# A change to a kernel

A Trainium2 kernel in raw Bass. Each change is traced through the code before it is run; then its result is given, and at the end why.

## The inputs

From the reference program:

~~~python
D_MODEL = 1024
BATCH = 1
SEQ = 1024
DEPTH = 1
N_META = 16
HGRN_HEAD_V = 128
HGRN_WIDTH = D_MODEL // 2
HGRN_HEADS = HGRN_WIDTH // HGRN_HEAD_V
HGRN_EXPAND = 128
HGRN_KDIM = HGRN_HEADS * HGRN_EXPAND
CHUNK = 64
POOL_WINDOWS = (2, 4, 8, 16)
POOL_GROUPS = len(POOL_WINDOWS)
POOL_WIDTH = D_MODEL // 2
POOL_GROUP_DIM = POOL_WIDTH // POOL_GROUPS
D_FF = 2816
CONV_WIDTH = 3
EPS = 1e-6
LOG_FLOOR = 1e-30
SPLITS = (HGRN_KDIM, HGRN_KDIM, HGRN_WIDTH, HGRN_WIDTH, POOL_WIDTH, D_MODEL, D_MODEL)
IN_COLS = sum(SPLITS)
ATT_HEADS = 8
ATT_KV_HEADS = 2
ATT_HEAD_DIM = 64
ATT_GROUP = ATT_HEADS // ATT_KV_HEADS
WINDOW = 128
BLOCK = 128
ML_HEADS = 4
ML_HEAD_DIM = 128
ML_CHUNK = 64
CONV_WIDTH_2 = 4
MEM_LEN = 256
X_HEADS = 4
X_HEAD_DIM = 128
N_GROUPS = 4
EXPERTS_PER_GROUP = 8
N_EXPERTS = N_GROUPS * EXPERTS_PER_GROUP
TOP_K = 2
D_EXPERT = 512
MOE_BLOCK = 128
ATT_Q = ATT_HEADS * ATT_HEAD_DIM
ATT_KV = ATT_KV_HEADS * ATT_HEAD_DIM
ML_W = ML_HEADS * ML_HEAD_DIM
def setup_inputs(seed=0):
    out = dict(first_inputs(seed))
    for name, value in second_inputs(seed + 1).items():
        if name != "x":
            out[name + "_2"] = value
    return out
def setup_inputs(seed=0):
    import zlib
    import numpy as np
    out = dict(_drawn_inputs(seed))
    spreads = {}
    factors = {'ffn_conv_b': 3.187,
     'conv_b_2': 7.349,
     'att_sinks_2': 3.051,
     'norm_att_out_2': 5.505,
     'norm_ml_out_2': 5.01,
     'norm_cross_2': 8.0,
     'norm_mem_2': 8.0,
     'norm_ffn_2': 4.099,
     'b_router_group_2': 5.819,
     'b_router_expert_2': 6.589,
     'norm_final_2': 2.815}
    for name, (base, spread) in spreads.items():
        noise = np.random.default_rng([zlib.crc32(name.encode()), seed]).standard_normal(out[name].shape)
        drawn = base * np.exp(spread * noise) if base else spread * noise
        out[name] = __import__('jax').numpy.asarray(drawn.astype(out[name].dtype))
    for name, factor in factors.items():
        out[name] = (out[name] * factor).astype(out[name].dtype)
    return out
~~~

## The kernel

This version passes the check below. Parts that the changes do not touch are left out, as marked.

~~~python
from contextlib import ExitStack
import concourse.bass as bass
from concourse import mybir
F32 = mybir.dt.float32
F32R = mybir.dt.float32r
I32 = mybir.dt.int32
U32 = mybir.dt.uint32
ALU = mybir.AluOpType
ACT = mybir.ActivationFunctionType
AX = mybir.AxisListType
ds = bass.ds
P = 128
D = 1024
KD = D // P
SEQ = 1024
META = 16
HEAD = P - META
WIDE = SEQ + P
CHUNKS = WIDE // P
# ... lines 20 to 39 left out
QH, DH = 8, 64
WIN = 128
# ... lines 42 to 50 left out
ROUTER = NG + NE
# ... lines 52 to 57 left out
def buffer(ctx, nc, name, shape, dt=F32, side="left"):
    return ctx.enter_context(nc.sbuf_tensor(name, shape, dt, side=side))
# ... lines 60 to 122 left out
def stage_load(nc, ctx, A, K, bank, h0, u, h0_dram, v_d, raw, w_in, early):
# ... lines 124 to 135 left out
    with ExitStack() as inner:
# ... lines 137 to 164 left out
        def _(sp):
# ... lines 166 to 169 left out
            def store(g):
                sp.wait_ge(low_kept, 2 * g + 3)
                sp.wait_ge(high_kept, 2 * g + 3)
                cols = slice(META + 2 * g * P if g else 0, META + (2 * g + 2) * P)
# ... lines 174 to 182 left out
            sp.dma_start(gain[:, :], A["mix_norm_pre"].to_broadcast([P, D])).then_inc(gain_in, 16)
# ... lines 184 to 189 left out
            for name, source, n in VECS:
                a = A[source]
                c = VEC[name]
                if name == "norm_att":
                    for e in range(2):
                        sp.dma_start(rows[c % P:c % P + n, c // P, e * DH:(e + 1) * DH],
                                     a[:, e * n * DH:(e + 1) * n * DH].rearrange("o (j d) -> (o j) d", d=DH)).then_inc(rows_in, 16)
# ... lines 197 to 257 left out
        def _(pe):
# ... lines 259 to 275 left out
            def values(c):
                at = 0 if c == 0 else META + (c - 1) * P
                part = slice(at, at + size(c))
# ... lines 279 to 523 left out
def stage_recur(nc, ctx, A, K, bank, u, q_d, k_d, lf_d, v_d, o, sig_d, pool_d, raw, wh, wl, pool_rows, proj):
    (lf0, lf1, qk0, qk1, v0, v1, summed, subbed, exped, scaled, scored, picked, turned, kd_kept, added, state_made, o_mm, o_kept,
     cleared) = sems(
        ctx, nc, "h", "lf0 lf1 qk0 qk1 v0 v1 summed subbed exped scaled scored picked turned kd_kept added state_made o_mm o_kept cleared")
# ... lines 528 to 538 left out
    with ExitStack() as inner:
# ... lines 540 to 563 left out
        def head(h):
            return slice(h * P, (h + 1) * P)
        @block.sync
        def _(sp):
# ... lines 568 to 575 left out
            def chunk(c):
                if c >= 2:
                    sp.wait_ge(o_mm, c - 1)
                sp.dma_start(kc[:, c % 2, :], k_d[c].rearrange("p h t -> p (h t)")).then_inc(qk_in[c % 2], 16)
                sp.dma_start(qc[:, c % 2, :], q_d[c].rearrange("p h t -> p (h t)")).then_inc(qk_in[c % 2], 16)
                sp.dma_start(vc[:, c % 2, :], v_d[c]).then_inc(v_in[c % 2], 16)
# ... lines 582 to 590 left out
            chunk(0)
            decays(1)
            chunk(1)
            weights(2)
            weights(3)
            for i in range(SLOTS):
# ... lines 597 to 599 left out
                if l == 0 and c and c + 1 < CHUNKS:
                    chunk(c + 1)
# ... lines 602 to 617 left out
        def _(pe):
# ... lines 619 to 627 left out
            def group(i):
# ... lines 629 to 639 left out
                m.then_inc(scored, 1)
# ... lines 641 to 670 left out
        def _(dve):
# ... lines 672 to 683 left out
            def differences(c, first, end):
# ... lines 685 to 689 left out
                for l in range(first, min(end, LEVELS)):
                    left, right = halves(b[:, :], l)
                    x_left, x_right = halves(x[:, s, l, :], l)
                    middle = left[:, :, (1 << l) - 1:1 << l].to_broadcast(list(left.shape))
                    dve.tensor_tensor(x_left, middle, left, ALU.subtract)
                    dve.tensor_tensor(x_right, right, middle, ALU.subtract)
                if end > LEVELS:
                    last = heads(b[:, :])[:, :, P - 1:P].to_broadcast([P, HALF, P])
# ... lines 698 to 711 left out
            def pick(i):
                c, l = divmod(i, GROUPS)
                dve.wait_ge(scored, i + 1)
                if i:
                    dve.wait_ge(picked, i)
                mask = level[:, l:l + 1, :].to_broadcast([P, HALF, P])
# ... lines 718 to 1108 left out
def stage_ffn(nc, ctx, A, K, bank, y, acc, h, h_store, u, inner_, raw, w_in, wh, wl, down_raw, down_in):
# ... lines 1110 to 1118 left out
    after = [vec[:, VEC["ffn_pre"] + k:VEC["ffn_pre"] + k + 1] for k in range(KD)]
    uh, ul = u
    with ExitStack() as inner:
# ... lines 1122 to 1151 left out
        def _(pe):
# ... lines 1153 to 1163 left out
            def first(e, splits, at, shift, k, done):
                for j, (c, w) in enumerate(splits):
                    out, cols = bank[at + j][:, 0:w], slice(shift + c, shift + c + w)
# ... lines 1167 to 1280 left out
def stage_down(nc, ctx, A, K, bank, hidden, y, acc, h, h_load, raw, w_in, wh, wl):
# ... lines 1282 to 1285 left out
    with ExitStack() as inner:
# ... lines 1287 to 1301 left out
        def _(pe):
            pe.sem_inc(used, 2)
            def step(half, k, s, first=False, last=False):
                pe.wait_ge(lo_made, ready(KF * half + k))
                for j in range(KD):
                    if first and half:
                        pe.wait_ge(kept, j + 1)
                    col = slice(j * P, (j + 1) * P)
# ... lines 1310 to 1386 left out
            act.preload_act_table_set(LN_EXP)
        @block.gpsimd
        def _(pool):
            for half in range(2):
                part = acc[:, half * BANK:(half + 1) * BANK]
                for j in range(KD):
                    n = KD * half + j
                    if n == 2 * KD - 1:
                        continue
                    pool.wait_ge(squared, n + 1)
                    if j == 0:
                        pool.tensor_copy(part, sqs[:, n % 4, :]).then_inc(added, 1)
                    else:
                        pool.wait_ge(added, n)
                        pool.tensor_tensor(part, part, sqs[:, n % 4, :], ALU.add).then_inc(added, 1)
AHEAD = 3
CT = 8
QTILE, KTILE, TILES2 = 8, 12, 13
GROUPS2 = (((640, 128), (2560, 264)), ((1792, 384),), ((2176, 384),))
WIDTHS2 = tuple(sum(n for _, n in g) for g in GROUPS2)
def stage_in2(nc, ctx, A, K, bank, y, h, h_store, u, qa, ka, va, qk, vm, og, cols, dist, sinks, rows_d):
    (gin0, gin1, w0, w1, misc, g_hi, g_lo, g_used, gmm, sig_made, g_kept, hi_made, lo_made, mm, taken, conv, conv_used, cleared,
     gates_made, rturned, act_rows, rows, aturned, cols_made, rows_out, made, logs, rstd_made, scaled, h_made, sq_made, sq_used, u_hi, u_lo, logs2,
     rstd2, turned2, rcol_made, stored) = sems(
        ctx, nc, "i", "gin0 gin1 w0 w1 misc g_hi g_lo g_used gmm sig_made g_kept hi_made lo_made mm taken conv conv_used cleared "
        "gates_made rturned act_rows rows aturned cols_made rows_out made logs rstd_made scaled h_made sq_made sq_used u_hi u_lo logs2 "
        "rstd2 turned2 rcol_made stored")
    g_in, w_in = (gin0, gin1), (w0, w1)
    ident, vec, reset, ones, eps = K["ident"], K["vec"], K["reset"], K["ones"], K["eps"]
    gain = [vec[:, VEC["ffn_post"] + k:VEC["ffn_post"] + k + 1] for k in range(KD)]
    into = [vec[:, VEC["norm_mix2"] + k:VEC["norm_mix2"] + k + 1] for k in range(KD)]
    EARLY = 6
    w = A["w_in_2"][0].rearrange("(k p) n -> p k n", p=P)
    cw, cb = VEC["conv_w2"], VEC["conv_b2"]
    LOADS = (16, 16, 32, 32, 48, 48, 64, 64, 96, 96, 128, 128, 144)
    HALF_IN = (32, 48, 64)
    uh, ul = u
    with ExitStack() as inner:
        raw = buffer(inner, nc, "i_raw", [P, KD * WIDTHS2[0]])
        wh = buffer(inner, nc, "i_w_hi", [P, KD * WIDTHS2[0]], F32R)
# ... lines 1427 to 1432 stand in the diff
        v_rows, q_rows = vm[0:ML_H, 0:4 * SEQ], qa[0:ML_H, :, :].rearrange("p k t -> p (k t)")
        gi, lf, m_, negm = (v_rows[:, j * SEQ:(j + 1) * SEQ] for j in range(4))
        b, a = (q_rows[:, j * SEQ:(j + 1) * SEQ] for j in range(2))
        row2 = q_rows[:, 2 * SEQ:4 * SEQ].rearrange("p (c r t) -> p c r t", r=2, t=P)
        v_heads = vm[:, :].rearrange("p (c h t) -> p c h t", c=NB, h=ML_H)
        rstd, token = va[:, 1:, :].rearrange("p c t -> p (c t)"), ka[:, P:P + SEQ]
        sq = [og[:, 2 * j:2 * j + 2, :].rearrange("p c t -> p (c t)") for j in range(2)]
        def wide_bank(i):
            return bank[4 + i % 2] if i >= NB else bank[(2 + i) % NB]
        def tile_bank(n, j):
            return bank[2 * ((n + 1) % 2) + j]
        def group(t, n):
            return t[:, 0:KD * WIDTHS2[n]].rearrange("p (k n) -> p k n", k=KD)
        def slot(t, n):
            return t[:, n % 2 * D:(n % 2 + 1) * D].rearrange("p (k n) -> p k n", k=KD)
        @block.sync
        def _(sp):
            def load_group(n):
                for h in range(2):
                    half, at = slice(4 * h, 4 * h + 4), 0
                    for c, size in GROUPS2[n]:
                        sp.dma_start(group(raw, n)[:, half, at:at + size], w[:, half, c:c + size]).then_inc(g_in[h], 16)
# ... lines 1455 to 1461 stand in the diff
            sp.wait_ge(g_lo, KD)
            for n in range(TILES2):
                if n >= 2:
                    sp.wait_ge(lo_made, n - 1)
                to = slot(raw, n)
                if n < QTILE:
                    sp.dma_start(to, w[:, :, 768 + n * P:768 + (n + 1) * P]).then_inc(w_in[n % 2], 16)
                elif n < KTILE:
                    for e in range(2):
                        c = (n - QTILE + 4 * e) * DH
                        sp.dma_start(to[:, :, e * DH:(e + 1) * DH], w[:, :, c:c + DH]).then_inc(w_in[n % 2], 16)
                else:
                    sp.dma_start(to, w[:, :, 4 * P:5 * P]).then_inc(w_in[n % 2], 16)
                if n == QTILE:
                    sp.wait_ge(rows, 12)
                    sp.dma_start(rows_d.rearrange("c r h t -> h c r t"), row2).then_inc(rows_out, 16)
            sp.wait_ge(lo_made, TILES2)
            load_group(1)
            sp.wait_ge(g_lo, 2 * KD)
            load_group(2)
            sp.wait_ge(rows_out, 16)
        @block.gpsimd
        def _(pool):
            pool.iota(dist[:, 1, :], [[-1, 2 * WIN]], base=WIN, channel_multiplier=1, allow_small_or_imprecise_dtypes=True).then_inc(made, 1)
            pool.wait_ge(made, 1)
            d = dist[:, 1, :]
            pool.affine_select(d, d, [[-1, 2 * WIN]], ALU.is_ge, -NEG, base=WIN, channel_multiplier=1).then_inc(made, 1)
            pool.wait_ge(made, 2)
            pool.affine_select(d, d, [[1, 2 * WIN]], ALU.is_gt, -NEG, base=0, channel_multiplier=-1).then_inc(made, 1)
            pool.wait_ge(made, 3)
            pool.affine_select(dist[:, 0, :], d, [[1, 2 * WIN]], ALU.is_ge, -NEG, base=-WIN, channel_multiplier=0)
        @block.tensor
        def _(pe):
            def wide(n, first=0):
                h, l = group(wh, n), group(wl, n)
                for c in range(first, NB):
                    i = NB * n + c
                    if NB <= i < NB + 2:
                        pe.wait_ge(sig_made, NB)
                    elif NB + 2 <= i < 2 * NB + 2:
# ... lines 1502 to 1629 left out
        def _(dve):
# ... lines 1631 to 1651 left out
            def take(n):
# ... lines 1653 to 1656 left out
                for j, (c, size) in enumerate(SEQS):
# ... lines 1658 to 1660 left out
                    elif n < KTILE:
                        x = dve.scalar_tensor_tensor(qa[:, n - QTILE, c:c + size], out, DH ** -0.5, factor, ALU.mult, ALU.mult)
                    else:
                        x = dve.tensor_tensor(ka[:, P + c:P + c + size], out, factor, ALU.mult)
# ... lines 1665 to 1675 left out
                    m.then_inc(conv if j < 3 else conv_used, 1)
            def rows_first():
                dve.wait_ge(rturned, 1)
                for j in range(2):
                    then(dve.tensor_copy(gi[:, j * BANK:(j + 1) * BANK], bank[4 + j][0:ML_H, :]))
                dve.wait_ge(act_rows, 4)
                for j in range(2):
                    half = slice(j * BANK, (j + 1) * BANK)
                    then(dve.scalar_tensor_tensor(lf[:, half], bank[6 + j][0:ML_H, :], 0.0, lf[:, half], ALU.min, ALU.subtract))
            def rows_second():
                then(dve.tensor_tensor_scan(m_, lf, gi, 0.0, ALU.add, ALU.max))
                for j in range(2):
                    half = slice(j * BANK, (j + 1) * BANK)
                    then(dve.tensor_tensor_scan(b[:, half], reset[0:ML_H, :], lf[:, half], 0.0, ALU.mult, ALU.add))
                then(dve.tensor_tensor(a, gi, b, ALU.subtract))
            def rows_third():
                b3, m3 = (x.rearrange("p (c t) -> p c t", t=P) for x in (b, m_))
                then(dve.tensor_tensor(row2[:, :, 0, :], b3, m3, ALU.subtract))
                then(dve.tensor_copy(row2[:, 0, 1, :], row2[:, 0, 0, :]))
                then(dve.tensor_tensor(row2[:, 1:, 1, :], row2[:, 1:, 0, :], m3[:, 0:NB - 1, P - 1:P].to_broadcast([ML_H, NB - 1, P]), ALU.add))
                then(dve.tensor_scalar(negm, m_, -1.0, None, ALU.mult))
            dve.memset(g[:, 0:AHEAD], 0.0).then_inc(cleared, 1)
            dve.memset(ka[:, 0:P], 0.0)
            dve.memset(va[:, 0, :], 0.0)
            dve.wait_ge(cleared, 1)
            dve.wait_ge(rstd_made, len(SEQS))
            scale(0)
            add(0)
            low_group(0, 0)
            for k in range(1, KD):
                scale(k)
                if k == 1:
                    low_stream(0)
                add(k)
                low_group(0, k)
                if k > 1:
                    low_stream(k - 1)
            low_stream(KD - 1)
            dve.wait_ge(turned2, 1)
            dve.tensor_copy(rcol[:, :], wide_bank(0)[:, BANK - NB:BANK]).then_inc(rcol_made, 1)
# ... lines 1716 to 1721 stand in the diff
            low(1)
            for n in range(QTILE):
                convolve(n)
                low(n + 2)
                if n == 0:
                    rows_first()
                elif n == 1:
                    rows_second()
                elif n == 2:
                    rows_third()
            dve.wait_ge(aturned, 1)
            dve.tensor_copy(cols[:, 0, :, :], bank[6][:, 0:NB * ML_H].rearrange("p (c h) -> p c h", h=ML_H)).then_inc(cols_made, 1)
            for n in range(QTILE, TILES2 - 2):
                take(n)
                low(n + 2)
            for n in range(TILES2 - 2, TILES2):
                take(n)
            for k in range(KD):
                low_group(1, k)
            for c in range(NB):
                dve.wait_ge(gmm, NB + c + 1)
                dve.tensor_scalar(v_heads[:, c, 0:3, 0:P], bank[4 + c % 2][:, 0:384].rearrange("p (h t) -> p h t", t=P), rcol[:, c:c + 1], None, ALU.mult).then_inc(g_kept, 1)
                if c == NB - 2:
                    for k in range(KD - 2):
                        low_group(2, k)
            for k in range(KD - 2, KD):
                low_group(2, k)
def stage_mixers(nc, ctx, A, K, bank, qa, ka, va, qk, vm, og, cols, dist, sinks, rows_d, mk, mv, mem_rows, w_in):
    (scored, logit, maxed, exped, root, turned, pt_kept, pvmm, small, spread, inverse_kept, scaled, sq_made, sums, logs, rstd_made, placed, v_wide) = sems(
        ctx, nc, "a", "scored logit maxed exped root turned pt_kept pvmm small spread inverse_kept scaled sq_made sums logs rstd_made placed v_wide")
    (bc0, bc1, rm_made, dec, gate_made, fmm, s_made, q_made, kt, kw_made, omm, den_made, hmade, umm, state,
     v_ones, hs_made, h2_made, hback, hb_kept, wexp) = sems(
        ctx, nc, "m", "bc0 bc1 rm_made dec gate_made fmm s_made q_made kt kw_made omm den_made hmade umm state v_ones "
        "hs_made h2_made hback hb_kept wexp")
    (mem_in, wk_in, wv0, wv1, mem_ss, mem_normed, mem_turned, mem_kept, kv_mm, kv_kept) = sems(
        ctx, nc, "e", "mem_in wk_in wv0 wv1 mem_ss mem_normed mem_turned mem_kept kv_mm kv_kept")
    bc_in = (bc0, bc1)
    w_kv = A["w_ckv_2"][0].rearrange("(k p) n -> p k n", p=P)
    MB = MEM // P
    ident, ones, vec, eps, causal = (K[n] for n in ("ident", "ones", "vec", "eps", "causal"))
    KEYS = 2 * WIN
    SC = P ** -0.5
    S, T = bank[0:2], bank[2:4]
    M, O, N, F = bank[4], bank[5], bank[6], bank[7]
    U = M
    LAST = NB - 1
    with ExitStack() as inner:
        lg = buffer(inner, nc, "logits", [P, 2, QH, KEYS])
        pt = buffer(inner, nc, "probs_t", [P, 2, QH, P])
        mx = buffer(inner, nc, "row_max", [P, 2, 3, QH])
        den = buffer(inner, nc, "row_den", [P, 2, 2, QH])
        vz = buffer(inner, nc, "values_wide", [P, CHUNKS, 2, P])
        att = buffer(inner, nc, "att_cols", [P, 2, QH * DH])
        inverse_row = buffer(inner, nc, "att_inverse", [P, QH * DH])
        att_sq = buffer(inner, nc, "att_squares", [P, QH * DH])
        att_r = buffer(inner, nc, "att_rstd", [P, P])
        bc = buffer(inner, nc, "m_rows", [P, 2, 2, BANK])
        sc = buffer(inner, nc, "m_s", [P, BANK])
        qw = buffer(inner, nc, "m_qw", [P, BANK])
        kw = buffer(inner, nc, "m_kw", [P, BANK])
        ws = buffer(inner, nc, "m_ws", [P, 2, ML_H])
        st = buffer(inner, nc, "m_c", [P, ML_H * VW])
        hr = buffer(inner, nc, "m_h", [P, BANK])
        h2 = buffer(inner, nc, "m_h_normed", [P, BANK])
        hd = buffer(inner, nc, "m_den", [P, 2, ML_H])
        hs = buffer(inner, nc, "m_ss", [P, 3, ML_H])
        mem_sums = buffer(inner, nc, "e_ss", [P, MB, 3])
        mt = buffer(inner, nc, "e_mem", [P, KD, MEM])
        wk = buffer(inner, nc, "e_wk", [P, KD, BANK])
        block = inner.enter_context(nc.Block())
        def heads(ap):
            return ap.rearrange("p (h t) -> p h t", t=P)
        def head(h):
            return slice(h * P, (h + 1) * P)
        def wide(h):
            return slice(h * VW, h * VW + P + 1)
        def result(h):
            return (O, N)[h // 2][:, h % 2 * VW:h % 2 * VW + P + 1]
        def change(h):
            return U[:, h * VW:h * VW + P + 1] if h < ML_H - 1 else N[:, 2 * VW:2 * VW + P + 1]
        def with_sum(c, h):
# ... lines 1803 to 1808 stand in the diff
                if c == 2:
                    sp.dma_start(mem_rows[:, :, :], A["mem_2"][0].rearrange("(b p) d -> p b d", p=P)).then_inc(mem_in, 16)
                    sp.dma_start(wk[:, :, :], w_kv[:, :, 0:BANK]).then_inc(wk_in, 16)
                if c == 4:
                    sp.wait_ge(kv_mm, 2)
                    sp.dma_start(wk[:, :, 0:MEM], w_kv[:, :, BANK:BANK + MEM]).then_inc(wv0, 16)
                if c == 6:
                    sp.wait_ge(kv_mm, 4)
                    sp.dma_start(wk[:, :, MEM:BANK], w_kv[:, :, BANK + MEM:2 * BANK]).then_inc(wv1, 16)
                    for n in range(2):
                        load_out2(sp, A, mem_rows[:, n, :], w_in[n], n + 4)
                if c >= 2:
                    sp.wait_ge(state, c)
                sp.dma_start(bc[:, c % 2, :, :], rows_d[c:c + 1, :, :, :].rearrange("a r h t -> a r (h t)").to_broadcast([P, 2, BANK])).then_inc(bc_in[c % 2], 16)
        @block.gpsimd
        def _(pool):
            ones_column = vm[:, :].rearrange("p (c h t) -> p c h t", c=NB, h=ML_H)[:, :, :, P:P + 1]
            pool.memset(ones_column, 1.0).then_inc(v_ones, 1)
            pool.memset(vz[:, :, :, :], 0.0).then_inc(v_wide, 1)
            pool.wait_ge(v_wide, 1)
            for kv in range(2):
                half = slice(kv * DH, (kv + 1) * DH)
                pool.tensor_copy(vz[:, :, kv, half], va[:, :, half]).then_inc(v_wide, 1)
# ... lines 1832 to 1847 stand in the diff
                for h in range(ML_H):
                    m = pe.matmul(M[:, head(h)], qk[:, 4 + h, chunk(c)], qk[:, h, chunk(c)], start=True, stop=True)
                m.then_inc(fmm, 1)
            def keys(c):
                if c:
                    pe.wait_ge(pt_kept, 4 * c)
                for h in range(ML_H):
                    m = pe.transpose(T[0][:, head(h)], qk[:, 4 + h, chunk(c)], ident[:, :])
                m.then_inc(kt, 1)
            def read(c):
                pe.wait_ge(s_made, c + 1)
                pe.wait_ge(q_made, c + 1)
                pe.wait_ge(state, c + 1)
                if c == 0:
                    pe.wait_ge(v_ones, 1)
                else:
                    pe.wait_ge(hmade, c)
                for h in range(ML_H):
                    pe.matmul(result(h), sc[:, head(h)], with_sum(c, h), start=True, stop=False)
                    m = pe.matmul(result(h), qw[:, head(h)], st[:, wide(h)], start=False, stop=True)
                m.then_inc(omm, 1)
            def memory_turn(j):
                pe.wait_ge(mem_normed, MB)
                if j:
                    pe.wait_ge(mem_kept, 2 * j)
                for r in range(2):
                    for b in range(MB):
                        m = pe.transpose(F[:, r * MEM + b * P:r * MEM + (b + 1) * P], mem_rows[:, b, (2 * j + r) * P:(2 * j + r + 1) * P], ident[:, :])
                m.then_inc(mem_turned, 1)
            def memory_project(j):
                pe.wait_ge(mem_kept, KD)
                pe.wait_ge(wk_in if j < 4 else (wv0, wv1)[(j - 4) // 2], 16)
                if j:
                    pe.wait_ge(kv_kept, j)
                if j >= 1:
                    pe.wait_ge(logs, j)
                for t in range(KD):
                    if j < 4:
                        m = pe.matmul(F[:, 0:MEM], wk[:, t, head(j)], mt[:, t, :], start=t == 0, stop=t == KD - 1)
                    else:
                        b, c = j % 2, (j - 4) // 2 * MEM
                        m = pe.matmul(F[:, 0:MEM], mt[:, t, b * P:(b + 1) * P], wk[:, t, c:c + MEM], start=t == 0, stop=t == KD - 1)
                m.then_inc(kv_mm, 1)
            def write(c):
                pe.wait_ge(kw_made, c + 1)
                for h in range(ML_H):
                    if h == ML_H - 1:
                        pe.wait_ge(hmade, c + 1)
                    m = pe.matmul(change(h), kw[:, head(h)], with_sum(c, h), start=True, stop=True)
                m.then_inc(umm, 1)
            def turn(n):
                for g in range(4):
                    if g == 0 and n:
                        pe.wait_ge(scaled, n)
                    if g == 1:
                        if n:
                            pe.wait_ge(hb_kept, n)
                        else:
                            pe.wait_ge(kw_made, 1)
                    if g >= 2:
                        pe.wait_ge(pt_kept, 4 * n + g - 1)
                    pe.wait_ge(exped, 8 * n + 2 * g + 2)
                    for r in range(4):
                        m = pe.transpose(T[1 - g % 2][:, r * P:(r + 1) * P], lg[:, n % 2, 2 * g + r // 2, (r % 2) * P:(r % 2 + 1) * P], ident[:, :])
                    m.then_inc(turned, 1)
            def weigh(n):
                if n == 0:
                    pe.wait_ge(v_wide, 3)
# ... lines 1916 to 1930 stand in the diff
                pe.wait_ge(sq_made, n + 1)
                pe.wait_ge(kv_kept, n + 1)
                for j in range(4):
                    m = pe.matmul(F[:, MEM:MEM + P], ones[:, :], att_sq[:, head(j)], start=j == 0, stop=j == 3)
                m.then_inc(sums, 1)
            def h_back(c):
                pe.wait_ge(h2_made, c + 1)
                if c < LAST:
                    pe.wait_ge(kw_made, c + 2)
                else:
                    pe.wait_ge(pt_kept, 4 * NB)
# ... lines 1942 to 1950 stand in the diff
                if i < LAST:
                    scores(i + 1, (0, 1))
                read(i)
                if i == 0:
                    memory_turn(0)
                    memory_turn(1)
                else:
                    memory_project(i - 1)
                write(i)
                if i < LAST:
                    scores(i + 1, (2, 3))
                if i == 0:
                    memory_turn(2)
                if i:
                    att_sums(i - 1)
                turn(i)
                if i < LAST:
                    keys(i + 1)
                weigh(i)
                spread_inverse(i)
                if i == 0:
                    memory_turn(3)
                if i < LAST:
                    decays(i + 1)
                else:
                    memory_project(i)
            h_back(LAST)
            att_sums(LAST)
        @block.vector
# ... lines 1980 to 1992 stand in the diff
                dve.wait_ge(logit, 4 * n + 2 * f + 2)
                dve.tensor_reduce(mx[:, s, 0, part], lg[:, s, part, :], AX.X, ALU.max).then_inc(maxed, 1)
                dve.wait_ge(maxed, made + 1)
                dve.tensor_tensor(mx[:, s, 0, part], mx[:, s, 0, part], sinks[:, part], ALU.max).then_inc(maxed, 1)
                dve.wait_ge(maxed, made + 2)
                dve.tensor_scalar(mx[:, s, 1, part], mx[:, s, 0, part], -1.0, None, ALU.mult)
                dve.tensor_tensor(mx[:, s, 2, part], sinks[:, part], mx[:, s, 0, part], ALU.subtract).then_inc(maxed, 1)
            def front(c):
                s = c % 2
                dve.wait_ge(bc_in[s], 16 * (c // 2) + 16)
                r0 = heads(bc[:, s, 0, :])
                dve.tensor_tensor(ws[:, s, :], cols[:, 0, c, :], r0[:, :, P - 1], ALU.add).then_inc(rm_made, 1)
                dve.wait_ge(rm_made, 2 * c + 1)
                dve.tensor_tensor(r0, r0, causal[:, :].unsqueeze(1).to_broadcast([P, ML_H, P]), ALU.add).then_inc(rm_made, 1)
            def queries(c):
                dve.wait_ge(gate_made, c + 1)
                if c:
                    dve.wait_ge(omm, c)
                dve.scalar_tensor_tensor(heads(qw[:, :]), qk[:, 0:4, chunk(c)], SC, heads(bc[:, c % 2, 1, :]), ALU.mult, ALU.mult).then_inc(q_made, 1)
            def weights(c):
                dve.wait_ge(dec, c + 1)
                dve.wait_ge(fmm, c + 1)
                if c:
                    dve.wait_ge(omm, c)
                dve.scalar_tensor_tensor(sc[:, :], bc[:, c % 2, 0, :], SC, M[:, :], ALU.mult, ALU.mult).then_inc(s_made, 1)
            def memory_keep(j):
                dve.wait_ge(mem_turned, j + 1)
                for r in range(2):
                    k = 2 * j + r
                    dve.tensor_scalar(mt[:, k, :], F[:, r * MEM:(r + 1) * MEM], vec[:, VEC["norm_mem"] + k:VEC["norm_mem"] + k + 1], None, ALU.mult).then_inc(mem_kept, 1)
            def memory_store(j):
                dve.wait_ge(kv_mm, j + 1)
                if j < 4:
                    dve.tensor_copy(mk[:, j, :], F[:, 0:MEM]).then_inc(kv_kept, 1)
                else:
                    b, c = j % 2, (j - 4) // 2 * MEM
                    dve.tensor_copy(mv[:, b, c:c + MEM], F[:, 0:MEM]).then_inc(kv_kept, 1)
            def hidden(c):
                dve.wait_ge(omm, c + 1)
                for e in range(2):
                    part = slice(2 * e, 2 * e + 2)
                    total = (O, N)[e][:, 0:2 * VW].rearrange("p (h t) -> p h t", t=VW)[:, :, P]
                    dve.scalar_tensor_tensor(hd[:, 0, part], total, -1.0, cols[:, 1, c, part], ALU.mult, ALU.max).then_inc(den_made, 1)
                for e in range(2):
                    part = slice(2 * e, 2 * e + 2)
# ... lines 2038 to 2054 left out
            def keep(n):
                for g in range(4):
# ... lines 2057 to 2059 left out
                    dve.tensor_copy(pt[:, :, 2 * g:2 * g + 2, :].rearrange("p r h t -> p h r t"), T[1 - g % 2][:, :].rearrange("p (h r t) -> p h r t", h=2, r=2)).then_inc(pt_kept, 1)
            def finish(n):
# ... lines 2062 to 2064 left out
                dve.tensor_tensor(den[:, s, 0, :], den[:, s, 0, :], mx[:, s, 2, :], ALU.add).then_inc(small, 1)
                dve.wait_ge(small, 2 * n + 1)
                dve.reciprocal(den[:, s, 1, :], den[:, s, 0, :]).then_inc(small, 1)
                dve.wait_ge(small, 2 * n + 2)
            def scale(n):
                dve.wait_ge(pvmm, n + 1)
                dve.wait_ge(inverse_kept, n + 1)
                if n >= 2:
                    dve.wait_ge(placed, n - 1)
                dve.tensor_tensor(att[:, n % 2, :], inverse_row[:, :], T[1][:, :], ALU.mult).then_inc(scaled, 1)
            def place(n):
                dve.wait_ge(rstd_made, n + 1)
                dve.tensor_tensor(qa[:, :, chunk(n)], heads(att[:, n % 2, :]), att_r[:, :].unsqueeze(1).to_broadcast([P, 4, P]), ALU.mult).then_inc(placed, 1)
# ... lines 2078 to 2116 left out
        def _(act):
# ... lines 2118 to 2126 left out
            def exponentials(n, f):
                s = n % 2
                act.wait_ge(maxed, 6 * n + 3 * f + 3)
                for h in range(4 * f, 4 * f + 4):
                    act.activation(lg[:, s, h, :], lg[:, s, h, :], ACT.Exp, bias=mx[:, s, 1, h:h + 1], accum_out=den[:, s, 0, h:h + 1]).then_inc(exped, 1)
                if f:
                    act.activation(mx[:, s, 2, :], mx[:, s, 2, :], ACT.Exp).then_inc(root, 1)
            def keep_inverse(n):
# ... lines 2135 to 2137 left out
                act.copy(inverse_row[:, :], S[0][:, :]).then_inc(inverse_kept, 1)
# ... lines 2139 to 2141 left out
            def att_root(n):
# ... lines 2143 to 2145 left out
                act.activation(att_r[:, :], F[:, MEM:MEM + P], ACT.Ln, bias=eps[:, 0:1], scale=1.0 / (QH * DH)).then_inc(logs, 1)
# ... lines 2147 to 2163 left out
            def keys(c):
                act.wait_ge(kt, c + 1)
                act.wait_ge(wexp, c + 1)
                for h in range(ML_H):
                    x = act.mul(kw[:, head(h)], T[0][:, head(h)], ws[:, c % 2, h:h + 1])
                x.then_inc(kw_made, 1)
            def h_out(c):
                act.wait_ge(hback, c + 1)
                for h in range(ML_H):
                    x = act.mul(qk[:, h, chunk(c)], T[0][:, head(h)], vec[:, VEC["norm_ml"] + h:VEC["norm_ml"] + h + 1])
# ... lines 2174 to 2206 left out
XH = 4
OUT2_LOADS = 48
def load_out2(sp, A, raw, w_in, n):
    source = A["w_out_2"][0][:, n * P:(n + 1) * P]
    to = raw.rearrange("p (k n) -> p k n", k=KD)
    for e in range(2):
        half = source[e * 4 * DH:(e + 1) * 4 * DH, :].rearrange("(j d) n -> d j n", d=DH)
        sp.dma_start(to[e * DH:(e + 1) * DH, 0:4, :], half).then_inc(w_in, 16)
    sp.dma_start(to[:, 4:KD, :], source[8 * DH:, :].rearrange("(k p) n -> p k n", p=P)).then_inc(w_in, 16)
def stage_out2(nc, ctx, A, K, bank, qa, h, h_load, uh, ul, acc, raw, wh, wl, w_in):
# ... lines 2217 to 2221 left out
    after = [vec[:, VEC["norm_cross"] + k:VEC["norm_cross"] + k + 1] for k in range(KD)]
# ... lines 2223 to 2228 left out
    def x(n):
        e, k = divmod(n, KD)
        return (qa[:, k, :] if k < 4 else h[:, k - 4, :])[:, e * BANK:(e + 1) * BANK]
# ... lines 2232 to 2358 left out
def stage_cross(nc, ctx, A, K, bank, h, uh, ul, acc, mk, mv, raw, first_hi, first_lo, w_in, wr, br, router_gain):
    (hi_made, lo_made, qmm, q_kept, summed, logs, rstd_made, scales_made, scored, maxed, negmax, exped, inverted, probs, turned,
     pt_kept, omm, co_hi, co_lo, wmm, h_made, router_in) = sems(
        ctx, nc, "x", "hi_made lo_made qmm q_kept summed logs rstd_made scales_made scored maxed negmax exped inverted probs turned "
# ... lines 2363 to 2369 left out
    with ExitStack() as inner:
# ... lines 2371 to 2375 left out
        pt = buffer(inner, nc, "x_probs_t", [P, 2 * XH, P])
        mx = buffer(inner, nc, "x_max", [P, 2, XH])
        den = buffer(inner, nc, "x_den", [P, 2, 2, XH])
# ... lines 2379 to 2387 left out
        def _(sp):
# ... lines 2389 to 2398 left out
            sp.dma_start(br[:, 0:NG], A["b_router_group_2"].to_broadcast([P, NG])).then_inc(router_in, 16)
            sp.dma_start(br[:, NG:ROUTER], A["b_router_expert_2"].to_broadcast([P, NE])).then_inc(router_in, 16)
            sp.dma_start(router_gain[:, :], A["norm_ffn_2"].to_broadcast([P, D])).then_inc(router_in, 16)
# ... lines 2402 to 2407 left out
        def _(pe):
# ... lines 2409 to 2416 left out
            def scores(n):
                pe.wait_ge(q_kept, 4 if n < 4 else 8)
                if n >= 2:
                    pe.wait_ge(exped, 4 * n - 4)
                for j in range(XH):
                    m = pe.matmul(bank[n % 2 * 2 + j // 2][:, (j % 2) * MEM:(j % 2 + 1) * MEM], q[:, j, n * P:(n + 1) * P], mk[:, j, :], start=True, stop=True)
                m.then_inc(scored, 1)
            def turn(n):
                pe.wait_ge(probs, n + 1)
# ... lines 2426 to 2431 left out
            def attend(n):
# ... lines 2433 to 2435 left out
                for j in range(XH):
                    for r in range(2):
                        m = pe.matmul(bank[6][:, j * P:(j + 1) * P], mv[:, r, j * P:(j + 1) * P], pt[:, 2 * j + r, :], start=r == 0, stop=r == 1)
# ... lines 2439 to 2462 left out
            scores(0)
            query(1, 0)
            pe.wait_ge(logs, 1)
            scores(1)
            for n in range(3):
# ... lines 2468 to 2470 left out
                scores(n + 2)
            turn(3)
            attend(3)
            scores(5)
            project(0, 0)
            for n in range(4, 7):
# ... lines 2477 to 2479 left out
                if n < 6:
                    scores(n + 2)
# ... lines 2482 to 2490 left out
        def _(dve):
            def maxima(n):
                s = n % 2
                dve.wait_ge(scored, n + 1)
# ... lines 2495 to 2499 left out
            def normalize(n):
                s = n % 2
                dve.wait_ge(exped, 4 * n + 4)
                dve.reciprocal(den[:, s, 1, :], den[:, s, 0, :]).then_inc(inverted, 1)
                dve.wait_ge(inverted, n + 1)
                dve.tensor_tensor(pr[:, s, :, :], pr[:, s, :, :], den[:, s, 1, :].unsqueeze(2).to_broadcast([P, XH, MEM]), ALU.mult).then_inc(probs, 1)
            def keep_turned(n):
                if n:
                    dve.wait_ge(omm, n)
                for g in range(2):
                    dve.wait_ge(turned, 2 * n + g + 1)
                    dve.tensor_copy(pt[:, 4 * g:4 * g + 4, :], bank[4 + g][:, :].rearrange("p (h t) -> p h t", h=4)).then_inc(pt_kept, 1)
# ... lines 2512 to 2547 left out
        def _(act):
# ... lines 2549 to 2556 left out
            def exponentials(n):
# ... lines 2558 to 2561 left out
                for j in range(XH):
                    act.activation(pr[:, s, j, :], bank[2 * s + j // 2][:, (j % 2) * MEM:(j % 2 + 1) * MEM], ACT.Exp, scale=rstd[:, 2, n:n + 1],
                                   bias=mx[:, s, j:j + 1], accum_out=den[:, s, 0, j:j + 1]).then_inc(exped, 1)
# ... lines 2565 to 2600 left out
def stage_route(nc, ctx, A, K, bank, h, gates, assigned, token, table, xn_d, wr, br, gain, raw, pieces_in):
# ... lines 2602 to 2606 left out
    with ExitStack() as inner:
# ... lines 2608 to 2611 left out
        lg = buffer(inner, nc, "r_logits", [P, NB, ROUTER])
# ... lines 2613 to 2617 left out
        both = buffer(inner, nc, "r_both", [P, NB + 1, NE])
        before = buffer(inner, nc, "r_before", [P, NB, NE])
# ... lines 2620 to 2709 left out
        def _(dve):
# ... lines 2711 to 2716 left out
            def over(ap, m):
                return ap.unsqueeze(2).to_broadcast([P, NB, m])
            def along(ap, m):
                return ap.unsqueeze(1).to_broadcast([P, NB, m])
# ... lines 2721 to 2733 left out
            then(dve.tensor_tensor(lg[:, :, :], bank[4][:, 0:NB * ROUTER].rearrange("p (b n) -> p b n", n=ROUTER), over(ss[:, 2, :], ROUTER), ALU.mult))
            then(dve.tensor_tensor(lg[:, :, :], lg[:, :, :], along(br[:, :], ROUTER), ALU.add))
            dve.wait_ge(iotas, 4)
            then(dve.tensor_reduce(sm[:, 0, :], lg[:, :, 0:NG], AX.X, ALU.max))
            dve.tensor_tensor(g4b[:, :, :], lg[:, :, 0:NG], over(sm[:, 0, :], NG), ALU.subtract).then_inc(act_rows, 1)
            then(dve.tensor_tensor(g4[:, :, :], lg[:, :, 0:NG], over(sm[:, 0, :], NG), ALU.is_equal))
# ... lines 2740 to 2744 left out
            for g in range(NG):
                then(dve.tensor_tensor(em[:, :, g * EPG:(g + 1) * EPG], lg[:, :, NG + g * EPG:NG + (g + 1) * EPG],
                                       g4[:, :, g:g + 1].to_broadcast([P, NB, EPG]), ALU.add))
# ... lines 2748 to 2793 left out
            def marks(ap, m, steps):
                return ap.unsqueeze(2).to_broadcast([P, ap.shape[1], m]), steps.unsqueeze(1).to_broadcast([P, ap.shape[1], m])
            then(dve.tensor_tensor(in_block[:, :, :], *marks(begin[:, :], MAXB, begins[:, :]), ALU.is_equal))
            then(dve.tensor_tensor(in_block[:, :, :], in_block[:, :, :], own[:, :].unsqueeze(2).to_broadcast([P, 2 * NB, MAXB]), ALU.mult))
# ... lines 2798 to 2801 left out
            then(dve.tensor_tensor(big[0:1, 0:extra, :], iota[0:1, 0:extra].unsqueeze(2).to_broadcast([1, extra, NE]), ex[0:1, 2, :].unsqueeze(1).to_broadcast([1, extra, NE]), ALU.is_ge))
# ... lines 2803 to 2814 left out
def stage_experts(nc, ctx, A, K, bank, assigned, token, table, xn_d, y_d, raw, pieces_in, h, gates, out):
# ... lines 2816 to 2823 left out
    with ExitStack() as inner:
# ... lines 2825 to 2849 left out
        def _(sp):
# ... lines 2851 to 2856 left out
            sp.dma_start(gain[:, :], A["norm_final_2"].rearrange("(a d) -> a d", a=1).to_broadcast([P, D])).then_inc(gain_in, 16)
# ... lines 2858 to 2927 left out
        def _(pe):
# ... lines 2929 to 2934 left out
            def three(out, hi, lo, q, c, first, last):
                col = slice(c, c + BANK)
# ... lines 2937 to 3062 left out
        def _(dve):
# ... lines 3064 to 3067 left out
            def rows_low(b):
                for h in range(2):
                    dve.wait_ge(x_hi, 2 * b + h + 1)
                    half = slice(KE * h, KE * h + KE)
# ... lines 3072 to 3127 left out
def program(nc, A, out):
# ... lines 3129 to 3138 left out
    with ExitStack() as ctx:
        K = constants(ctx, nc)
        buffer(ctx, nc, "edge", [P, 2 * LINE - 8], side="right")
        bank = [ctx.enter_context(nc.psum_tensor(f"bank{j}", [P, BANK], F32)) for j in range(8)]
        before = nc.snapshot_sems()
# ... lines 3144 to 3169 left out
        with ExitStack() as ffn:
# ... lines 3171 to 3192 left out
            qa = buffer(att, nc, "qa", [P, 4, SEQ], side="right")
            vm = buffer(mixers, nc, "vm", [P, NB * ML_H * VW], side="right")
            ka = buffer(mixers, nc, "ka", [P, WIDE], side="right")
            y = [qa[:, k, :] for k in range(4)] + [vm[:, k * SEQ:(k + 1) * SEQ] for k in range(4)]
            wh, wl = (b[:, :, :, :].rearrange("p s k n -> p s (k n)") for b in (wh, wl))
            stage_down(nc, ctx, A, K, bank, hidden, y, ka[:, P:P + SEQ], h, h1_d[:, :, TAPS - 1:], down_raw, down_in, wh, wl)
        end_part(nc, before)
        memory, router = ExitStack(), ExitStack()
        with mixers:
# ... lines 3202 to 3204 left out
            sinks = buffer(mixers, nc, "sinks", [P, QH], side="right")
            va = buffer(mixers, nc, "va", [P, CHUNKS, P], side="right")
            with ExitStack() as pair:
                u_pair = [tiles_of(buffer(pair, nc, n, [P, KD, SEQ], F32R)) for n in ("u_mix_hi", "u_mix_lo")]
                stage_in2(nc, ctx, A, K, bank, y, h, h2_d, u_pair, qa, ka, va, h, vm, og, cols, dist, sinks, rows_d)
# ... lines 3210 to 3213 left out
            stage_mixers(nc, ctx, A, K, bank, qa, ka, va, h, vm, og, cols, dist, sinks, rows_d, mk, mv, raw, w_in)
        with memory:
# ... lines 3216 to 3218 left out
            with att:
                stage_out2(nc, ctx, A, K, bank, qa, h, h2_d, uh, ul, acc, raw, wh, wl, w_in)
# ... lines 3221 to 3230 left out
_INS = ["x", "meta_tokens", "mix_norm_pre", "mix_norm_post", "w_in", "hgrn_lower_bounds", "hgrn_out_norm", "w_branch_hgrn",
        "pool_proj", "pool_scale", "w_branch_pool", "w_out", "ffn_norm_pre", "ffn_norm_post", "ffn_w_gate", "ffn_w_up",
        "ffn_conv_w", "ffn_conv_b", "ffn_w_down", "mem_2", "norm_mix_2", "w_in_2", "b_gates_2", "conv_w_2", "conv_b_2",
        "att_sinks_2", "norm_att_out_2", "norm_ml_out_2", "w_out_2", "norm_cross_2", "norm_mem_2", "w_cq_2", "w_ckv_2",
# ... lines 3235 to 3251 left out
~~~

## The check

Each version is built for the chip and then run in the instruction-level simulator with its race detector on. The run must end, and the outputs must be finite and agree with the reference within bounds. A version can fail by a data race, a semaphore race, a deadlock, NaN or inf, wrong values, a read of memory that it has not written, or a refusal by the build. The simulator fills memory that was never written with NaN and refuses most reads of bytes that still belong to an earlier tile.

## Change 1, to the kernel above

~~~diff
--- before.py
+++ after.py
@@ -1427,6 +1427,7 @@
         wl = buffer(inner, nc, "i_w_lo", [P, KD * WIDTHS2[0]], F32R)
         g = buffer(inner, nc, "i_conv_in", [P, AHEAD + SEQ])
         gb = buffer(inner, nc, "i_gate_bias", [P, 2 * ML_H])
+        loaded_sinks = buffer(inner, nc, "i_sinks", [P, QH])
         gt = buffer(inner, nc, "i_gates", [P, NB, 2 * ML_H])
         rcol = buffer(inner, nc, "i_rstd_cols", [P, NB])
         block = inner.enter_context(nc.Block())
@@ -1455,7 +1456,7 @@
                         at += size
             load_group(0)
             sp.dma_start(gb[:, :], A["b_gates_2"].to_broadcast([P, 2 * ML_H])).then_inc(misc, 16)
-            sp.dma_start(sinks[:, :], A["att_sinks_2"].to_broadcast([P, QH])).then_inc(misc, 16)
+            sp.dma_start(loaded_sinks[:, :], A["att_sinks_2"].to_broadcast([P, QH])).then_inc(misc, 16)
             for k in range(0, KD, 2):
                 sp.wait_ge(h_made, k + 2)
                 sp.dma_start(h_store[:, k:k + 2, :], h[:, k:k + 2, :]).then_inc(stored, 16)
@@ -1716,6 +1717,7 @@
             dve.wait_ge(h_made, KD)
             dve.wait_ge(stored, 16 * (KD // 2))
             dve.wait_ge(misc, 32)
+            dve.tensor_copy(sinks[:, :].rearrange("p (g r) -> p g r", r=2), loaded_sinks[:, :].rearrange("p (r g) -> p g r", r=2))
             dve.wait_ge(sig_made, NB)
             dve.tensor_tensor(gt[:, :, :], gt[:, :, :], gb[:, :].unsqueeze(1).to_broadcast([P, NB, 2 * ML_H]), ALU.add).then_inc(gates_made, 1)
             low(0)
@@ -1803,6 +1805,8 @@
             return vm[:, (c * ML_H + h) * VW:(c * ML_H + h) * VW + P + 1]
         def chunk(c):
             return slice(c * P, (c + 1) * P)
+        def score(g, r):
+            return S[r][:, g % 2 * KEYS:(g % 2 + 1) * KEYS]
         @block.sync
         def _(sp):
             for c in range(NB):
@@ -1832,16 +1836,15 @@
         @block.tensor
         def _(pe):
             def scores(n, groups):
+                if groups[0] == 0 and n >= 2:
+                    pe.wait_ge(inverse_kept, n - 1)
+                if 4 * n + groups[0] >= 2:
+                    pe.wait_ge(logit, 4 * n + groups[0])
                 for g in groups:
-                    if g == 0 and n >= 2:
-                        pe.wait_ge(inverse_kept, n - 1)
-                    if 4 * n + g >= 2:
-                        pe.wait_ge(logit, 4 * n + g - 1)
                     for r in range(2):
-                        h = 2 * g + r
-                        part = slice(h // 4 * DH, (h // 4 + 1) * DH)
-                        m = pe.matmul(S[g % 2][:, r * KEYS:(r + 1) * KEYS], qa[part, h % 4, chunk(n)], ka[part, n * P:n * P + KEYS], start=True, stop=True)
-                    m.then_inc(scored, 1)
+                        part = slice(r * DH, (r + 1) * DH)
+                        m = pe.matmul(score(g, r), qa[part, g, chunk(n)], ka[part, n * P:n * P + KEYS], start=True, stop=True)
+                m.then_inc(scored, 2)
             def decays(c):
                 if c:
                     pe.wait_ge(state, c + 1)
@@ -1916,15 +1919,16 @@
                 pe.wait_ge(pt_kept, 4 * n + 4)
                 for kv in range(2):
                     for r in range(2):
-                        m = pe.matmul(T[1][:, :], vz[:, n + r, kv, :], pt[:, r, kv * 4:kv * 4 + 4, :], start=kv == r == 0, stop=kv == r == 1)
+                        probs = pt[:, r, :, :].rearrange("p (g e) t -> p e g t", e=2)[:, kv]
+                        m = pe.matmul(T[1][:, :], vz[:, n + r, kv, :], probs, start=kv == r == 0, stop=kv == r == 1)
                 m.then_inc(pvmm, 1)
             def spread_inverse(n):
                 pe.wait_ge(small, 2 * n + 2)
                 if n < LAST:
-                    pe.wait_ge(logit, 4 * n + 7)
+                    pe.wait_ge(logit, 4 * n + 8)
                 for j in range(4):
                     for e in range(2):
-                        inverse = den[:, n % 2, 1, 4 * e + j:4 * e + j + 1].to_broadcast([P, DH])
+                        inverse = den[:, n % 2, 1, 2 * j + e:2 * j + e + 1].to_broadcast([P, DH])
                         m = pe.matmul(S[0][e * DH:(e + 1) * DH, head(j)], inverse, ident[:, :], start=True, stop=True)
                 m.then_inc(spread, 1)
             def att_sums(n):
@@ -1942,9 +1946,10 @@
                 for h in range(ML_H):
                     m = pe.transpose(T[0][:, head(h)], h2[:, head(h)], ident[:, :])
                 m.then_inc(hback, 1)
-            scores(0, range(4))
+            scores(0, (0, 1))
             decays(0)
             keys(0)
+            scores(0, (2, 3))
             for i in range(NB):
                 if i:
                     h_back(i - 1)
@@ -1980,13 +1985,13 @@
         def _(dve):
             def logits(n, groups):
                 d = dist[:, 0 if n == 0 else 1, :]
+                dve.wait_ge(scored, 4 * n + groups[1] + 1)
                 for g in groups:
-                    dve.wait_ge(scored, 4 * n + g + 1)
                     if n >= 2 and g == 0:
                         dve.wait_ge(turned, 4 * n - 4)
                     for r in range(2):
-                        h = 2 * g + r
-                        m = dve.scalar_tensor_tensor(lg[:, n % 2, h, :], d, -(2.0 ** (-8.0 * (h + 1) / QH)), S[g % 2][:, r * KEYS:(r + 1) * KEYS], ALU.mult, ALU.add)
+                        h = g + 4 * r
+                        m = dve.scalar_tensor_tensor(lg[:, n % 2, 2 * g + r, :], d, -(2.0 ** (-8.0 * (h + 1) / QH)), score(g, r), ALU.mult, ALU.add)
                     m.then_inc(logit, 1)
             def maxima(n, f):
                 s, part, made = n % 2, slice(4 * f, 4 * f + 4), 3 * (2 * n + f)
~~~

### Trace

1. Hunks in order.
- `stage_in2` gains `loaded_sinks` `[P, QH]`, 32 bytes per partition.
- The sinks DMA now lands in `loaded_sinks`, still on `misc`.
- The vector engine gains a `tensor_copy` from `loaded_sinks` to `sinks` after `wait_ge(misc, 32)`, with a permuted view.
- `score(g, r)` picks `S[r]`, columns `g % 2 * 256` onward.
- `scores` waits once per call, pairs heads by partition half `r`, and increments `scored` by 2 once.
- `weigh` reads `pt` by a strided view. `spread_inverse` waits `logit >= 4n+8` and reads `den` column `2j+e`.
- The opening `scores(0, range(4))` becomes (0,1), `decays(0)`, `keys(0)`, (2,3).
- `logits` waits once per call, uses `h = g + 4r`, and writes slot `2g+r`.

2. New buffer. The only writer of `loaded_sinks` is the DMA that increments `misc` by 16. The `gb` DMA gives the other 16. The wait for 32 therefore means both have landed in full, and the copy follows that wait. Growth is 32 bytes and the total cannot be formed, because the constants are left out, so no sum is made.

3. The permutation. Does `sinks` slot `2g+r` receive head `g+4r`? The output view `"p (g r) -> p g r"` with r=2 puts element (g,r) at 2g+r. The input view `"p (r g) -> p g r"` with r=2 puts it at 4r+g. Slot 1 gets head 4, slot 2 head 1, slot 7 head 7. Both operands are SBUF fp32 of shape [P,4,2] with element-aligned steps. There is one input, so the two-input quadrant hang does not arise. The following instruction touches `gt` and `gb` only. `sinks` is next used in `stage_mixers`, a later block; the neighbouring memsets of `ka[:, 0:P]` and `va[:, 0, :]` also cross that block boundary without a semaphore of their own, and the block's end lies between.

4. Scores operands. Old head `h` sat at partitions `h // 4 * 64` and column block `h % 4`. New (g,r) reads `qa[r*64:(r+1)*64, g, ...]`, which is head 4r+g. Keys come from `ka[part]`, key/value head r, which serves heads 4r to 4r+3. `logits` uses `h = g + 4 * r` for the slope: slot 1 has h=4 and slope exponent 5, slot 6 has h=3. These agree.

5. Banks and row tiles. For groups (0,1) the writes run S[0] 0:256, S[1] 0:256, S[0] 256:512, S[1] 256:512. Could row tiles 0 and 64 write one bank at once? The Trainium skill's PSUM page says different row tiles may not write one bank × quadrant together. Here r=0 always goes to bank 0 and r=1 to bank 1, so that closes. Each matmul has `start=True, stop=True`, so clearing the written-bits of a whole bank cuts off no accumulation. A single output is 256 fp32 columns within one bank.

6. Reuse of S by the tensor engine.
- n=0, (0,1): 0 < 2, no wait, `scored` becomes 2.
- n=0, (2,3): `logit >= 2`. Both earlier groups have been read from both banks. `scored` becomes 4.
- n=1, (0,1): `logit >= 4`; (2,3): `logit >= 6`.
- n=4, (0,1): `inverse_kept >= 3`, `logit >= 16`; (2,3): `logit >= 18`.
- n=7: `inverse_kept >= 6`, `logit >= 28`, then 30.

Every wait covers all readers of both banks. `inverse_kept >= n-1` covers `spread_inverse(n-2)`, the last one issued before `scores(n, (0,1))`, whose output in S[0] the scalar engine copies away. No spread comes between the two halves of one n.

7. The vector side. `logits` waits `scored >= 4n + groups[1] + 1`: 4n+2 for (0,1), 4n+4 for (2,3). The increment of 2 sits on the last matmul. The TensorE page says matmuls complete in program order, so all four results have landed. The old per-group waits went with it and the pair wait covers them. Would a call `logits(0, range(4))` break this? It would wait for 2 only and then read groups 2 and 3 early. The calls stand in the lines left out after `place`, so this stays open. The printed use of `groups[1]` fits pairs and would fail at build for single groups.

8. Is `then_inc(scored, 2)` legal? The overview lists compute semaphores as stepping by 1, while `pe.sem_inc(used, 2)` stands in `stage_down`; that is a separate semaphore instruction, so it does not settle an increment attached to a matmul. The Trainium skill does not describe a build refusal for 2. A small risk remains.

9. Deadlock at start. The tensor engine runs (0,1), `decays(0)`, `keys(0)`, then waits `logit >= 2`. Those logits need only `scored >= 2`. Moving decays and keys ahead adds no wait visible for c=0. In steady state the old largest waits were 4n for (0,1) and 4n+2 for (2,3), the same as the new ones. Neither vector wait needs the pair's own logits.

10. `spread_inverse(n)` overwrites S[0]. The live data there is now g=2 and g=3 of n+1 with r=0. The last is read at `logit` 4(n+1)+4 = 4n+8, which is the new wait; for n=0 that is 8. Could the increment from 7 to 8 depend on the spread? Groups 2 and 3 of n+1 come from `scores(i + 1, (2, 3))`, issued before `spread_inverse(i)`, and within one pair call nothing lies between them. For n=LAST all logits were already needed by `exped` and `small`. This closes.

11. Softmax slots. `maxima(n, f)` waits `4n+2f+2` and works on slots 4f to 4f+3, which are groups 2f and 2f+1. `sinks[:, part]` is permuted alike. `exponentials` works per slot with `mx` bias and `den` sum. `turn` group g transposes slots 2g and 2g+1, and `keep` writes `pt` slots 2g and 2g+1. All of these go by slot. The guard `turned >= 4n-4` at g=0 still precedes the first write of the reused `lg` half.

12. `weigh`. The view `"p (g e) t -> p e g t"` followed by `[:, kv]` gives slots kv, 2+kv, 4+kv, 6+kv: shape [P,4,128], 512 moving columns, slot stride 256 elements. Partitions remain dim 0, and the innermost run is contiguous. Columns g*128+t with rows kv*64+d are head 4kv+g, the old layout of T[1], since `vz` holds values only in half kv. The start flag is set at kv=r=0 and the stop at kv=r=1, all in one full-row accumulation.

13. Inverse. Row half e, column block j of S[0] needs head 4e+j, whose slot is 2j+e. The line reads `2 * j + e`. `scale` then multiplies like with like, and `place` and the norm see the unchanged layout.

14. Weighing. The head order is carried consistently through sinks, slopes, probabilities and inverses. The riskiest new access is the overwrite of S[0] by `spread_inverse`, closed by `pe.wait_ge(logit, 4 * n + 8)`. The unprinted `logits` calls and the increment of 2 are the remaining doubts. The forecast is a pass.

Verdict before the run: it passes the check (chance of passing: 86 in 100).

### Result

The version passed the check. It also gave the right result on a Trainium2 chip.

## Why change 1 passed

A near version failed with a data race:

~~~text
PsumBankConflict: PSUM bank conflict (core 0): DVE READ(bank0) and the earlier PE WRITE(bank0) both use PSUM bank 0, partitions 0-31, and nothing orders them: the earlier instruction is PE instruction #9262 and engine DVE is only synchronized with PE instructions through #9261.
Prior Instruction I-10636 :  PE Matmult out=[dt.float32@bank0_set+256:[[512, 128], [1, 256]]] in=[dt.float32@ka_set:[[1152, 64], [1, 256]], dt.float32@qa_set+1024:[[4096, 64], [1, 128]]] start_tensor_calc=True stop_tensor_calc=True tile_size=(64, 128) tile_position=(0, 0) 
[cut]
~~~

From that version to this one:

~~~diff
--- before.py
+++ after.py
@@ -1837,13 +1837,13 @@
         def _(pe):
             def scores(n, groups):
+                if groups[0] == 0 and n >= 2:
+                    pe.wait_ge(inverse_kept, n - 1)
+                if 4 * n + groups[0] >= 2:
+                    pe.wait_ge(logit, 4 * n + groups[0])
                 for g in groups:
-                    if g == 0 and n >= 2:
-                        pe.wait_ge(inverse_kept, n - 1)
-                    if 4 * n + g >= 2:
-                        pe.wait_ge(logit, 4 * n + g - 1)
                     for r in range(2):
                         part = slice(r * DH, (r + 1) * DH)
                         m = pe.matmul(score(g, r), qa[part, g, chunk(n)], ka[part, n * P:n * P + KEYS], start=True, stop=True)
-                    m.then_inc(scored, 1)
+                m.then_inc(scored, 2)
             def decays(c):
                 if c:
@@ -1947,7 +1947,8 @@
                     m = pe.transpose(T[0][:, head(h)], h2[:, head(h)], ident[:, :])
                 m.then_inc(hback, 1)
-            scores(0, range(4))
+            scores(0, (0, 1))
             decays(0)
             keys(0)
+            scores(0, (2, 3))
             for i in range(NB):
                 if i:
@@ -1985,6 +1986,6 @@
             def logits(n, groups):
                 d = dist[:, 0 if n == 0 else 1, :]
+                dve.wait_ge(scored, 4 * n + groups[1] + 1)
                 for g in groups:
-                    dve.wait_ge(scored, 4 * n + g + 1)
                     if n >= 2 and g == 0:
                         dve.wait_ge(turned, 4 * n - 4)
~~~

`score(g, r)` spreads every group over both banks, `S[0]` and `S[1]`. The easiest break is therefore the tensor engine writing group g+1 into a bank while the vector engine reads group g from it.

The near version kept `m.then_inc(scored, 1)` per group and `dve.wait_ge(scored, 4 * n + g + 1)`. Its message names a PE write at `bank0_set+256` with `qa_set+1024` and `ka_set` offset 0. That is n=0, g=1, r=0, PE #9262. DVE was synchronized only through #9261, so the read is likely group 0's. The columns differ, but the bank and partitions are the same. The rule comes from the message and the Trainium skill's PSUM page: order accesses by bank × quadrant, not by address.

Here both matmul groups precede `m.then_inc(scored, 2)`, and DVE waits `4 * n + groups[1] + 1` before reading. The next pair waits `pe.wait_ge(logit, 4 * n + groups[0])`, so no score write meets a logits read. Splitting `scores(0, range(4))` gives n=0 the same pairs. Before the change, `S[g % 2]` put neighbouring groups in different banks.

The trace in hindsight. The forecast was right. Steps 6 and 7 decided it together: the writer waits for whole pairs (2, 4, 6, then 16 and 18 at n=4, and 28 and 30 at n=7), and the reader waits for 4n+2 or 4n+4. 

Step 7 left the unprinted `logits` calls open, and the pass shows they fit the pair waits. Step 8 doubted `then_inc(scored, 2)` on a matmul; the build accepted it, and the chip run gave the right result. Step 3 leaned on the block's end to order `sinks`; no fault was reported there. Step 14 ranked the `spread_inverse` overwrite as riskiest, while the near version shows the reads within a pair to be at least as exposed.

To carry over. When a change spreads one group's matmul outputs over several PSUM banks, recheck every semaphore by bank × quadrant: a reader on another engine must be ordered after all writes issued to that bank × quadrant before the writer's wait for that read, even when the columns are disjoint.
